# A change to a kernel

A Trainium2 kernel in Tile for eight cores. Each change is traced through the code before it is run; then its result is given, and at the end why.

## The inputs

From the reference program:

~~~python
D_MODEL = 1024
BATCH = 1
SEQ = 1024
DEPTH = 1
CHUNK = 64
D_MIX = D_MODEL
D_CONV = D_MIX // 2
CONV_GROUPS = 8
CONV_WIDTH = 31
HEAD_DIM = 64
N_HEADS = (D_MIX - D_CONV) // HEAD_DIM
N_KV = 2
GROUP = N_HEADS // N_KV
WINDOW = 128
WINDOW_CHUNKS = WINDOW // CHUNK
IN_COLS = 2 * D_CONV + N_HEADS * HEAD_DIM + 2 * N_KV * HEAD_DIM
N_EXPERTS = 32
TOP_K = 4
D_FF = D_MODEL
SWIGLU_LIMIT = 7.0
SWIGLU_ALPHA = 1.702
EXPERT_BLOCK = 128
EPS = 1e-5
kernel_name = "hybrid_conformer_swa_sink_moe_block"
_drawn_inputs = setup_float32
def setup_float32(seed: int = 0) -> dict:
    key = jax.random.key(0)
    ks = jax.random.split(key, 20)
    f32 = jnp.float32
    nrm = lambda k, shape, s: jax.random.normal(k, shape, f32) * s
    return {
        "x": nrm(ks[0], (BATCH, SEQ, D_MODEL), 1.0),
        "norm1_g": 1.0 + nrm(ks[1], (D_MODEL,), 0.02),
        "w_in": nrm(ks[2], (D_MODEL, IN_COLS), D_MODEL ** -0.5),
        "conv_w": nrm(ks[3], (CONV_WIDTH, D_CONV), CONV_WIDTH ** -0.5),
        "conv_b": nrm(ks[4], (D_CONV,), 0.02),
        "conv_ln_g": 1.0 + nrm(ks[5], (D_CONV,), 0.02),
        "conv_ln_b": nrm(ks[6], (D_CONV,), 0.02),
        "q_norm_g": 1.0 + nrm(ks[7], (HEAD_DIM,), 0.02),
        "k_norm_g": 1.0 + nrm(ks[8], (HEAD_DIM,), 0.02),
        "sinks": nrm(ks[9], (N_HEADS,), 1.0),
        "w_out": nrm(ks[10], (D_MIX, D_MODEL), D_MIX ** -0.5),
        "norm2_g": 1.0 + nrm(ks[11], (D_MODEL,), 0.02),
        "router_w": nrm(ks[12], (D_MODEL, N_EXPERTS), D_MODEL ** -0.5),
        "router_b": nrm(ks[13], (N_EXPERTS,), 0.01),
        "w1": nrm(ks[14], (N_EXPERTS, D_MODEL, 2 * D_FF), D_MODEL ** -0.5),
        "b1": nrm(ks[15], (N_EXPERTS, 2 * D_FF), 0.02),
        "w2": nrm(ks[16], (N_EXPERTS, D_FF, D_MODEL), D_FF ** -0.5),
        "b2": nrm(ks[17], (N_EXPERTS, D_MODEL), 0.02),
    }
def setup_float32(seed=0):
    import zlib
    import numpy as np
    out = dict(_drawn_inputs(seed))
    spreads = {}
    factors = {'q_norm_g': 6.055, 'k_norm_g': 3.577, 'sinks': 4.121, 'b1': 5.498, 'b2': 6.289}
    for name, (base, spread) in spreads.items():
        noise = np.random.default_rng([zlib.crc32(name.encode()), seed]).standard_normal(out[name].shape)
        drawn = base * np.exp(spread * noise) if base else spread * noise
        out[name] = __import__('jax').numpy.asarray(drawn.astype(out[name].dtype))
    for name, factor in factors.items():
        out[name] = (out[name] * factor).astype(out[name].dtype)
    return out
def setup_inputs():
    return {k: jnp.asarray(v).astype(jnp.bfloat16) for k, v in setup_float32(0).items()}
~~~

## The kernel

This version passes the check below. Parts that the changes do not touch are left out, as marked.

~~~python
import numpy as np
import ml_dtypes
import concourse.bass as bass
from concourse import mybir
from concourse.libnrt import PhysicalAddress, get_dma_mask_from_physical
from concourse.replica_groups import logical_to_physical_core_id
BF = mybir.dt.bfloat16
F32 = mybir.dt.float32
U32 = mybir.dt.uint32
I32 = mybir.dt.int32
ET = mybir.EngineType
AF = mybir.ActivationFunctionType
OP = mybir.AluOpType
AX = mybir.AxisListType
GROUPS = [list(range(8))]
EPS = 1e-5
W = 32
NE = 4
def input_shard_spec():
    return {}
def kernel(tc, ins, outs):
    nc = tc.nc
    out = outs[0]
    PS = bass.MemoryType.PSUM
    V, S, P, T, G = nc.vector, nc.scalar, nc.sync, nc.tensor, nc.gpsimd
# ... lines 26 to 41 left out
    with ExitStack() as es:
        big = es.enter_context(tc.tile_pool(name="big", bufs=1))
        wk = es.enter_context(tc.tile_pool(name="wk", bufs=1))
        pa = es.enter_context(tc.tile_pool(name="pa", bufs=5, space=PS))
        pcp = es.enter_context(tc.tile_pool(name="pcp", bufs=1, space=PS))
        pt = es.enter_context(tc.tile_pool(name="pt", bufs=2, space=PS))
        def bank():
            return pa.tile([128, 512], F32, name="bank")
        def tbank():
            return pt.tile([128, 1024], BF, name="tbank")
        es.enter_context(tc.manual_schedule(engines={ET.PE, ET.Activation, ET.DVE, ET.SP}))
        front = es.enter_context(ExitStack())
        front.enter_context(tc.manual_schedule(engines={ET.Pool}))
        K48 = 49152
        R0 = K48 + 24576
        R1 = K48 + 32768
        F = 2 * K48
        D = 3 * K48
        M = 3 * K48 + 32768
        r0 = [R0]
        def early(shape, dtype, name):
            n = int(np.prod(shape[1:])) * (4 if dtype in (F32, U32, I32) else 2)
            t = big.tile(shape, dtype, name=name, offset=r0[0])
            r0[0] += (n + 31) // 32 * 32
            assert r0[0] <= R0 + 8192
            return t
        xb = big.tile([128, 1024], BF, name="xb", offset=M)
        xa = big.tile([128, 1024], BF, name="xa", offset=F + 30720)
        w_qkv = [big.tile([128, 2, 768], BF, name=f"w_qkv{i}", offset=F + 3072 * i) for i in range(4)]
        w_cv = [big.tile([128, 4, 1024], BF, name=f"w_cv{i}", offset=F + 12288 + 8192 * i) for i in range(2)]
        w_o = [big.tile([128, 4, 1024], BF, name=f"w_o{i}", offset=F + 32768 + 8192 * i) for i in range(2)]
        win = ins["w_in"].rearrange("(k p) f -> p k f", p=128)
        wout = ins["w_out"].rearrange("(k p) f -> p k f", p=128)
        cb = wk.tile([128, 512], BF, name="cb")
# ... lines 76 to 87 left out
        flag = wk.tile([64, 1], F32, name="flag")
# ... lines 89 to 106 left out
        lngb = big.tile([128, 2, 512], BF, name="lngb", offset=M + 14336)
# ... lines 108 to 113 left out
        b2t = big.tile([32, 1024], BF, name="b2t", offset=M + 16384)
# ... lines 115 to 118 left out
        for e in range(NE):
            base = (e % 3) * K48
            w1t.append([big.tile([128, 2048], BF, name=f"w1_{e}_{k}", offset=base + 4096 * k) for k in range(8)])
            w2t.append([big.tile([128, 2, 1024], BF, name=f"w2_{e}_{k}", offset=base + 32768 + 4096 * k) for k in range(4)])
        gate = [None]
        def gated(load):
            if gate[0] is not None:
                tc.add_manual_dep(load.ins, gate[0].ins.name,
                                  mybir.DependencyInfo(mybir.DependencyClass.Sync, mybir.DependencyReason.DATA),
                                  reason="the exchange goes before the later experts' weights")
        def load_w1(e, ks=range(8)):
            src1 = ins["w1"][bass.ds(pid * 4 + e, 1)].rearrange("o (k p) f -> p (o k) f", p=128)
            for k in ks:
                gated(P.dma_start(out=w1t[e][k][:], in_=src1[:, k, :]))
        def load_w2(e):
            src2 = ins["w2"][bass.ds(pid * 4 + e, 1)].rearrange("o (k p) f -> p (o k) f", p=128)
            for k in range(4):
                gated(P.dma_start(out=w2t[e][k][:], in_=src2[:, 2 * k:2 * k + 2, :]))
        g2b = big.tile([128, 1024], BF, name="g2b", offset=M + 12288)
        P.dma_start(out=g2b[:], in_=ins["norm2_g"][:].rearrange("(r c) -> r c", r=1).partition_broadcast(128))
        load_w1(0)
        load_w2(0)
        load_w1(1, range(4))
        nhalf = wk.tile([128, 16], F32, name="nhalf")
        V.memset(nhalf[:], -0.5)
        onesf = big.tile([128, 128], F32, name="onesf", offset=D + 32256)
# ... lines 145 to 147 left out
        oi = wk.tile([1, 9, 4], I32, name="oi")
        V.memset(oi[:], 0)
        xls, xgs, sgs = [], [], []
        for lst, nme in ((xls, "xl"), (xgs, "xg"), (sgs, "sg")):
            for i in range(3 if nme == "xl" else 2):
                t = wk.tile([128, 256], BF, name=f"{nme}{i}")
                V.memset(t[:], 0.0)
                lst.append(t)
        yc = wk.tile([128, 2, 4, 256], BF, name="yc")
        V.memset(yc[:], 0.0)
        vA = wk.tile([128, 82], F32, name="vA")
        vB = early([128, 124], BF, "vB")
        g1m = wk.tile([128, 8], F32, name="g1m")
        uh = big.tile([128, 8, 192], BF, name="uh", offset=R1)
        ul = big.tile([128, 8, 192], BF, name="ul", offset=R1 + 3072)
        uc = big.tile([128, 8, 160], BF, name="uc", offset=R1 + 6144)
        junk = big.tile([128, 1024], BF, name="junk", offset=F + 28672)
        wm = tbank()
        for i in range(16):
            T.transpose(wm[:, (i % 8) * 128:(i % 8 + 1) * 128], cb[:, 0:128], ident)
        tb0 = tbank()
        for k in range(8):
            T.transpose(tb0[:, k * 128:(k + 1) * 128], xb[:, k * 128:(k + 1) * 128], ident)
# ... lines 171 to 175 left out
        tg = pcp.tile([128, 512], F32, name="pc")
        T.matmul(tg[:, 0:8], lhsT=rowsA[0:8, :], rhs=ident[0:8, 0:8], start=True, stop=True)
        V.tensor_scalar(out=g1m[:], in0=tg[:, 0:8], scalar1=-1.0, scalar2=None, op0=OP.add)
        tb1 = tbank()
        for k in range(8):
            T.transpose(tb1[:, k * 64:(k + 1) * 64], xa[0:64, k * 128:(k + 1) * 128], ident[0:64, 0:64])
# ... lines 182 to 190 left out
        e2 = wk.tile([128, 2], F32, name="e2")
        ms = wk.tile([128, 2], F32, name="ms")
        rab = wk.tile([128, 2], F32, name="rab")
# ... lines 194 to 199 left out
        diag = big.tile([128, 4, 31, 128], BF, name="diag", offset=D)
# ... lines 201 to 204 left out
        def taps(eng, ct, t0):
            tn = min(4, 31 - t0)
            if eng is S:
                for t in range(t0, t0 + tn):
                    S.activation(out=diag[:, ct, t, :], in_=ident, func=AF.Copy, scale=vBf[:, t * 4 + ct:t * 4 + ct + 1])
                return
            eng.tensor_tensor(out=diag[:, ct, t0:t0 + tn, :], in0=ident.unsqueeze(1).to_broadcast([128, tn, 128]),
                              in1=vB3[:, ct, t0:t0 + tn].unsqueeze(2).to_broadcast([128, tn, 128]), op=OP.mult)
        dgb = big.tile([128, 128], F32, name="dgb", offset=D + 31744)
# ... lines 214 to 226 left out
        for p in onG[:9]:
            taps(G, *p)
        pskB, pskA, psq = bank(), bank(), bank()
        for c in range(4):
            for grp in range(2):
                for i, u in enumerate((uh, ul)):
                    for kk in range(2):
                        k = 2 * c + kk
                        f = dict(start=(i == 0 and k == 0), stop=(i == 1 and k == 7))
                        if grp == 0:
                            T.matmul(pskB[:, 0:256], lhsT=u[:, k, 64:192], rhs=w_qkv[c][:, kk, 512:768], **f)
                            T.matmul(pskA[:, 0:256], lhsT=u[:, k, 0:128], rhs=w_qkv[c][:, kk, 512:768], **f)
                        else:
                            T.matmul(psq[:, 0:512], lhsT=u[:, k, 64:192], rhs=w_qkv[c][:, kk, 0:512], **f)
        tbv = tbank()
        T.transpose(tbv[:, 0:82], rowsA[:], ident[0:82, 0:82])
        V.tensor_copy(vA[:], tbv[:, 0:82])
        g2T = vA[:, 8:16]
        gqk = wk.tile([64, 1], F32, name="gqk")
# ... lines 246 to 248 left out
        b1l = wk.tile([128, 64], F32, name="b1l")
        V.tensor_scalar(out=b1l[:], in0=vA[:, 16:80], scalar1=1.0, scalar2=None, op0=OP.add)
        pb = pcp.tile([128, 512], F32, name="pc")
# ... lines 252 to 255 left out
        ssq = wk.tile([128, 12], F32, name="ssq")
        sq = big.tile([128, 512], F32, name="sq", offset=M + 10240)
        sq2 = big.tile([128, 256], F32, name="sq2", offset=R1 + 15104)
        rq = wk.tile([128, 12], F32, name="rq")
        qn = big.tile([128, 8, 64], F32, name="qn", offset=R1 + 9984)
        kn = big.tile([128, 2, 2, 64], F32, name="kn", offset=R1 + 12032)
# ... lines 262 to 274 left out
        for i, (ps, r) in enumerate(((pskA, ra), (pskB, rb))):
# ... lines 276 to 279 left out
        for i, ps in enumerate((pskA, pskB)):
            V.tensor_tensor(out=kn[:, i], in0=ps[:, 0:128].rearrange("p (h d) -> p h d", d=64),
                            in1=rq[:, 8 + 2 * i:10 + 2 * i].unsqueeze(2).to_broadcast([128, 2, 64]), op=OP.mult)
        z = big.tile([128, 4, 160], BF, name="z", offset=R1 + 8704)
        kT = big.tile([64, 2, 2, 128], F32, name="kT", offset=R1 + 4096)
        qT = big.tile([64, 2, 8, 64], F32, name="qT", offset=R1)
        rb2 = rbh[:].unsqueeze(1).to_broadcast([128, 2, 160])
        gss = [big.tile([128, 2, 160], F32, name=f"gs{cp}", offset=F + 9216 + 1280 * cp) for cp in range(2)]
        def conv_in(cp):
            pv, pg = bank(), bank()
            for part, ps in ((1, pg), (0, pv)):
                for c2 in range(2):
                    col = part * 512 + (cp * 2 + c2) * 128
                    for k in range(8):
                        T.matmul(ps[:, c2 * 160:(c2 + 1) * 160], lhsT=w_cv[k // 4][:, k % 4, col:col + 128], rhs=uc[:, k, :],
                                 start=(k == 0), stop=(k == 7))
            return pv, pg
        def gate_a(cp, pg):
            V.tensor_tensor(out=gss[cp][:], in0=pg[:, 0:320].rearrange("p (c t) -> p c t", c=2), in1=rb2, op=OP.mult)
            S.activation(out=gss[cp][:], in_=gss[cp][:], func=AF.Tanh)
        def gate_b(cp, pv):
            V.scalar_tensor_tensor(out=gss[cp][:], in0=gss[cp][:], scalar=1.0, in1=rb2, op0=OP.add, op1=OP.mult)
            V.tensor_tensor(out=z[:, cp * 2:cp * 2 + 2, :], in0=gss[cp][:], in1=pv[:, 0:320].rearrange("p (c t) -> p c t", c=2), op=OP.mult)
# ... lines 303 to 307 left out
        pv1, pg1 = conv_in(1)
        tk = bank()
        for i in range(4):
            T.transpose(tk[0:64, i * 128:(i + 1) * 128], kn[:, i // 2, i % 2, :], identf[:])
        S.activation(out=kT[:].rearrange("p a g c -> p (a g c)"), in_=tk[0:64, 0:512], func=AF.Copy, scale=gqk[:])
        for hh in range(2):
            tq = bank()
            for h in range(4):
                T.transpose(tq[0:64, h * 128:(h + 1) * 128], qn[:, hh * 4 + h, :], identf[:])
            dst = qT[:, :, hh * 4:(hh + 1) * 4, :].rearrange("p c h t -> p h c t")
            src = tq[0:64, :].rearrange("p (h c t) -> p h c t", h=4, c=2)
            if hh == 0:
                S.activation(out=dst, in_=src, func=AF.Copy)
                gate_a(1, pg1)
# ... lines 322 to 324 left out
        mx = wk.tile([128, 2, 4], F32, name="mx")
        nmx = wk.tile([128, 2, 4], F32, name="nmx")
        den = wk.tile([128, 2, 4], F32, name="den")
        esk = wk.tile([128, 2, 4], F32, name="esk")
        ex = big.tile([128, 2, 4, 128], BF, name="ex", offset=R1 + 13056)
        pn = big.tile([128, 2, 4, 128], BF, name="pn", offset=R1 + 6144)
        pT = big.tile([128, 2, 4, 128], BF, name="pT", offset=R1 + 9984)
        mixT = big.tile([128, 8, 128], BF, name="mixT", offset=M + 2048)
        scs = [bank(), bank()]
        for c in range(2):
            for hp in range(4):
# ... lines 336 to 355 left out
        st = wk.tile([128, 4, 6], F32, name="st")
        mv = wk.tile([128, 2], F32, name="mv")
        rl = wk.tile([128, 1], F32, name="rl")
        pc = pcp.tile([128, 512], F32, name="pc")
        def conv(ct):
            acc = pc[:, ct * 128:(ct + 1) * 128] if ct < 3 else pc3[:, 0:128]
            T.matmul(acc, lhsT=ones[0:1, :], rhs=cvb[:, ct * 128:(ct + 1) * 128], start=True, stop=False)
            for tap in range(31):
                T.matmul(acc, lhsT=z[:, ct, 2 + tap:130 + tap], rhs=diag[:, ct, tap, :],
                         start=False, stop=(tap == 30))
        pc3 = bank()
        for ct in range(3):
            conv(ct)
        for c in range(2):
            tb = tbank()
            for hp in range(4):
                T.transpose(tb[:, hp * 128:(hp + 1) * 128], pn[:, c, hp, :], ident)
            S.activation(out=pT[:, c].rearrange("p a b -> p (a b)"), in_=tb[:, 0:512], func=AF.Copy)
        for ct in range(3):
            V.bn_stats(out=st[:, ct, :], in_=pc[:, ct * 128:(ct + 1) * 128])
# ... lines 376 to 381 left out
        for c in range(2):
            ov = bank()
            ovs.append(ov)
            for hp in range(4):
                T.matmul(ov[:, hp * 128:(hp + 1) * 128], lhsT=vv[c][:, hp // 2, :, :], rhs=pT[:, c, hp, :], start=True, stop=True)
            for h2 in range(2):
                S.activation(out=mixT[h2 * 64:(h2 + 1) * 64, 4:8, c * 64:(c + 1) * 64],
                             in_=ov[h2 * 64:(h2 + 1) * 64, :].rearrange("p (h a t) -> p h a t", h=4, a=2)[:, :, h2, :], func=AF.Copy)
        ph = [bank(), bank()]
        for n in range(2):
            T.matmul(ph[n][:], lhsT=ident, rhs=xb[:, n * 512:(n + 1) * 512], start=True, stop=False)
# ... lines 393 to 395 left out
        y1 = big.tile([128, 512], F32, name="y1", offset=F)
        th = big.tile([128, 512], F32, name="th", offset=F + 2048)
        zs = big.tile([128, 512], BF, name="zs", offset=F + 4096)
# ... lines 399 to 405 left out
        for i, v_ in enumerate(hv):
            V.scalar_tensor_tensor(out=zs[:, v_], in0=th[:, v_], scalar=1.0, in1=y1[:, v_], op0=OP.add, op1=OP.mult)
            tbz = tbank()
            for c2 in range(2):
                ct = 2 * i + c2
# ... lines 411 to 415 left out
        h = big.tile([128, 1024], F32, name="h", offset=M + 4096)
        hT = big.tile([128, 8, 128], F32, name="hT", offset=F + 5120)
        vn = big.tile([128, 1024], BF, name="vn", offset=M + 8192)
        vcols = [slice(0, 512), slice(512, 768), slice(768, 1024)]
        vall = [big.tile([128, 8, v_.stop - v_.start], BF, name=f"vall{v_.start}", offset=D + 16 * v_.start) for v_ in vcols]
        msg = wk.tile([128, 32], BF, name="msg")
        msga = wk.tile([128, 8, 4], BF, name="msga")
# ... lines 423 to 425 left out
        def to_all(i, dst, src, **how):
            how = how or dict(repeat="R p f -> S p R f")
            to_wait.append((cc.sems[i], cc.remote_dma_broadcast_einops(dst, src, remote_sem=cc.sems[i], **how), dst))
        ss2 = wk.tile([128, 2], F32, name="ss2")
        r2 = wk.tile([128, 1], F32, name="r2")
# ... lines 431 to 437 left out
        for n in range(2):
            ps = bank()
            for k in range(4):
                T.transpose(ps[:, k * 128:(k + 1) * 128], h[:, (n * 4 + k) * 128:(n * 4 + k + 1) * 128], identf[:])
# ... lines 442 to 448 left out
        for i in range(2):
            to_all(i, vall[i][:], vn[:, vcols[i]])
        pl = bank()
        for k in range(8):
            T.matmul(pl[:, 0:32], lhsT=hT[:, k, :], rhs=rwf[:, k, :], start=(k == 0), stop=(k == 7))
# ... lines 454 to 459 left out
        i8f = early([128, 8], F32, "i8f")
        V.tensor_copy(i8f[:], i8[:])
        oh = early([128, 32, 4], F32, "oh")
        V.tensor_tensor(out=oh[:], in0=iota.unsqueeze(2).to_broadcast([128, 32, 4]),
                        in1=i8f[:, 0:4].unsqueeze(1).to_broadcast([128, 32, 4]), op=OP.is_equal)
        mskb = early([128, 32], BF, "mskb")
        with nc.allow_low_precision("0 or 1"):
            V.tensor_reduce(out=mskb[:], in_=oh[:], axis=AX.X, op=OP.add)
        pr = bank()
        T.matmul(pr[:, 0:32], lhsT=tri, rhs=mskb[:], start=True, stop=True)
        rk = early([128, 32], F32, "rk")
        V.tensor_scalar(out=rk[:], in0=mskb[:], scalar1=-1000.0, scalar2=1000.0, op0=OP.mult, op1=OP.add)
        gate[0] = V.tensor_tensor(out=msg[:], in0=rk[:], in1=pr[:, 0:32], op=OP.add)
        to_all(3, msga[:], msg[:].rearrange("p (s f) -> p s f", f=4), rearrange="R p S f -> S p R f")
        to_all(2, vall[2][:], vn[:, vcols[2]])
        for sem, inc, dst in to_wait:
            cc.wait_inc(sem, inc, acquire=[dst])
        gb.close()
        ge = early([128, 32], F32, "ge")
        nm = wk.tile([128, 1], F32, name="nm")
        V.tensor_scalar(out=nm[:], in0=m8[:, 0:1], scalar1=-1.0, scalar2=None, op0=OP.mult)
        S.activation(out=ge[:], in_=lg[:], func=AF.Exp, bias=nm[:])
        gm = early([128, 32], F32, "gm")
        gs = wk.tile([128, 1], F32, name="gsum")
        V.scalar_tensor_tensor(out=gm[:], in0=ge[:], scalar=1.0, in1=mskb[:], op0=OP.mult, op1=OP.mult, accum_out=gs[:])
        V.reciprocal(out=gs[:], in_=gs[:])
        gt = wk.tile([128, 32], BF, name="gt")
        V.tensor_scalar(out=gt[:], in0=gm[:], scalar1=gs[:], scalar2=None, op0=OP.mult)
        key = wk.tile([1, 32], F32, name="key")
        pcnt = bank()
        T.matmul(pcnt[0:1, 0:32], lhsT=ones[:, 0:1], rhs=mskb[:], start=True, stop=True)
        wmb = pcp.tile([128, 512], F32, name="pc")
        for i in range(5):
            T.matmul(wmb[:], lhsT=ident, rhs=cb[:], start=True, stop=True)
        V.scalar_tensor_tensor(out=key[:], in0=pcnt[0:1, 0:32], scalar=float(W), in1=cb[0:1, 257:289], op0=OP.is_gt, op1=OP.mult)
        top = wk.tile([1, 16], F32, name="top")
        ov = wk.tile([1, 18], I32, name="ov")
        V.max(out=top[:, 0:8], in_=key[:])
        V.tensor_copy(ov[:, 0:1], top[:, 0:1])
        S.activation(out=sgs[0][:, 0:1], in_=nhalf[:, 0:1], func=AF.Sigmoid)
        load_w1(1, range(4, 8))
        load_w2(1)
        XC = 3 * K48 + 16384
        def overflow():
            spot = [XC + 8192]
            def late(shape, dtype, name):
                n = int(np.prod(shape[1:])) * (4 if dtype in (F32, U32, I32) else 2)
                t = big.tile(shape, dtype, name=name, offset=spot[0])
                spot[0] += (n + 31) // 32 * 32
                assert spot[0] <= XC + 16384
                return t
            worst = nc.values_load(ov[0:1, 0:1], min_val=0, max_val=32, skip_runtime_bounds_check_because="1 + an expert's index, or 0")
            WX = 128 - W
            with tc.If(worst > 0):
                V.match_replace(out=key[:], in_to_replace=top[:, 0:8], in_values=key[:], imm_value=0.0)
                V.max(out=top[:, 8:16], in_=key[:])
                V.tensor_copy(ov[:, 0:16], top[:])
                V.tensor_scalar(out=top[:], in0=top[:], scalar1=0.5, scalar2=None, op0=OP.is_gt)
                nov = late([1, 1], F32, "nov")
                V.tensor_reduce(out=nov[:], in_=top[:], axis=AX.X, op=OP.add)
                V.tensor_copy(ov[:, 16:17], nov[:])
                times = nc.values_load(ov[0:1, 16:17], min_val=1, max_val=16, skip_runtime_bounds_check_because="512 / 33 < 16")
                with tc.For_i(0, times, 1) as it:
                    e1 = nc.values_load(ov[0:1, bass.ds(it, 1)], engines=[ET.SP, ET.DVE], min_val=1, max_val=32,
                                        skip_runtime_bounds_check_because="1 + an expert's index")
                    ex_ = e1 - 1
                    wa = [big.tile([128, 2048], BF, name=f"wa{k}", offset=F + 4096 * k) for k in range(8)]
                    wb = [big.tile([128, 2, 1024], BF, name=f"wb{k}", offset=F + 32768 + 4096 * k) for k in range(4)]
                    b1r = late([16, 128], BF, "b1r")
                    P.dma_start(out=b1r[:], in_=ins["b1"][bass.ds(ex_, 1), :].rearrange("o (r c) -> (o r) c", c=128))
                    srca = ins["w1"][bass.ds(ex_, 1)].rearrange("o (k p) f -> p (o k) f", p=128)
                    srcb = ins["w2"][bass.ds(ex_, 1)].rearrange("o (k p) f -> p (o k) f", p=128)
                    for k in range(8):
                        P.dma_start(out=wa[k][:], in_=srca[:, k, :])
                    for k in range(4):
                        P.dma_start(out=wb[k][:], in_=srcb[:, 2 * k:2 * k + 2, :])
                    tb = tbank()
                    T.transpose(tb[:, 0:16], b1r[:], ident[0:16, 0:16])
                    b1x = late([128, 16], F32, "b1x")
                    V.tensor_copy(b1x[:], tb[:, 0:16])
                    V.tensor_scalar(out=b1x[:, 8:16], in0=b1x[:, 8:16], scalar1=1.0, scalar2=None, op0=OP.add)
                    pk = late([128, WX], BF, "pk")
                    V.tensor_tensor(out=pk[:], in0=cb[:, 256 + W:384], in1=msg[:, bass.ds(ex_, 1)].to_broadcast([128, WX]), op=OP.is_equal)
                    pkg = late([128, WX], BF, "pkg")
                    V.tensor_tensor(out=pkg[:], in0=pk[:], in1=gt[:, bass.ds(ex_, 1)].to_broadcast([128, WX]), op=OP.mult)
                    over = spot[0]
                    vo = late([128, 1024], BF, "vo")
                    for v_, va in zip(vcols, vall):
                        V.tensor_copy(vo[:, v_].unsqueeze(1), va[:, bass.ds(pidv, 1), :])
                    xx = late([128, 8, WX], BF, "xx")
                    for hh in range(2):
                        ps = bank()
                        for k in range(4):
                            T.matmul(ps[:, k * WX:(k + 1) * WX], lhsT=vo[:, (hh * 4 + k) * 128:(hh * 4 + k + 1) * 128], rhs=pk[:], start=True, stop=True)
                        V.tensor_copy(xx[:, hh * 4:hh * 4 + 4, :], ps[:, 0:4 * WX].rearrange("p (k w) -> p k w", k=4))
                    ax = late([128, 8, WX], BF, "ax")
                    xgx, xlx, sgx = (late([128, WX], BF, n_) for n_ in ("xgx", "xlx", "sgx"))
                    for j in range(8):
                        ps = bank()
                        for part in range(2):
                            for k in range(8):
                                T.matmul(ps[:, part * 256:part * 256 + WX], lhsT=wa[k][:, part * 1024 + j * 128:part * 1024 + (j + 1) * 128],
                                         rhs=xx[:, k, :], start=(k == 0), stop=(k == 7))
                        V.tensor_scalar(out=xgx[:], in0=ps[:, 0:WX], scalar1=b1x[:, j:j + 1], scalar2=7.0, op0=OP.add, op1=OP.min)
                        S.activation(out=sgx[:], in_=xgx[:], func=AF.Sigmoid, scale=1.702)
                        V.tensor_scalar(out=xlx[:], in0=ps[:, 256:256 + WX], scalar1=b1x[:, 8 + j:9 + j], scalar2=8.0, op0=OP.add, op1=OP.min)
                        V.scalar_tensor_tensor(out=xlx[:], in0=xlx[:], scalar=-6.0, in1=xgx[:], op0=OP.max, op1=OP.mult)
                        V.tensor_tensor(out=ax[:, j, :], in0=sgx[:], in1=xlx[:], op=OP.mult)
                    tb = tbank()
                    T.transpose(tb[0:WX, 0:128], pkg[:], ident)
                    ct_ = late([WX, 128], BF, "ct_")
                    S.activation(out=ct_[:], in_=tb[0:WX, 0:128], func=AF.Copy)
                    yx = big.tile([WX, 1024], BF, name="yx", offset=over)
                    for n in range(2):
                        ps = bank()
                        for j in range(8):
                            T.matmul(ps[0:WX, :], lhsT=ax[:, j, :], rhs=wb[j // 2][:, j % 2, n * 512:(n + 1) * 512], start=(j == 0), stop=(j == 7))
                        S.activation(out=yx[:, n * 512:(n + 1) * 512], in_=ps[0:WX, :], func=AF.Copy)
                        ps = bank()
                        T.matmul(ps[:], lhsT=ct_[:], rhs=yx[:, n * 512:(n + 1) * 512], start=True, stop=True)
                        V.tensor_tensor(out=h[:, n * 512:(n + 1) * 512], in0=ps[:], in1=h[:, n * 512:(n + 1) * 512], op=OP.add)
        sel = big.tile([128, 32, W], BF, name="sel", offset=M + 12288)
        xc = [[big.tile([128, 4, 256], BF, name=f"xc{e}{hh}", offset=XC + 4096 * e + 2048 * hh) for hh in range(2)] for e in range(2)]
        actc = big.tile([128, 8, 256], BF, name="actc", offset=M + 8192)
        ys = big.tile([128, 2, 4, 2, 8, 16], BF, name="ys", offset=M + 12288)
        mlt = wk.tile([128, 8, 4], BF, name="mlt")
        pick = wk.tile([128, NE, 8, W], BF, name="pick")
        def offsets():
            V.tensor_scalar(out=mlt[:], in0=msga[:], scalar1=float(W), scalar2=None, op0=OP.is_lt)
            po = bank()
            for s in range(8):
                T.matmul(po[0:1, 4 * s:32].rearrange("p (a b) -> p a b", b=4), lhsT=ones[:, 0:1],
                         rhs=mlt[:, s, :].unsqueeze(1).to_broadcast([128, 8 - s, 4]), start=(s == 0), stop=(s == 7))
            pick_one(0)
            V.tensor_copy(oi[:, 1:8, :].rearrange("p a b -> p (a b)"), po[0:1, 0:28])
            V.tensor_scalar(out=oi[:, 8, :], in0=po[0:1, 28:32], scalar1=16.0, scalar2=None, op0=OP.max)
        def pick_one(e):
            V.tensor_tensor(out=pick[:, e], in0=iota.unsqueeze(1).to_broadcast([128, 8, W]),
                            in1=msga[:, :, e:e + 1].to_broadcast([128, 8, W]), op=OP.is_equal)
        bounds = dict(min_val=0, max_val=256 - W, skip_runtime_bounds_check_because="sums of at most 7 counts clamped to 32")
        nb = dict(min_val=16, max_val=256, skip_runtime_bounds_check_because="sum of 8 counts clamped to 32")
        PEt, At, Vt = ET.PE, ET.Activation, ET.DVE
        offs, sr = {}, {}
        ysends = []
        def dyn(ap, et, e):
            return ap.shape_from_register(sr[et, e])
        def load_offs(e):
            _, offs[e] = nc.values_load_multi_w_load_instructions(oi[0:1, 0:8, e], engines=[Vt, At], **bounds)
        def vtok(s, k):
            i = 0 if k < 4 else k // 2 - 1
            c = k * 128 - vcols[i].start
            return vall[i][:, s, c:c + 128]
        def gather_mm(e, b):
            s0, k0 = 4 * (b // 2), 4 * (b % 2)
            ps = bank()
            for i in range(4):
                for k in range(4):
                    T.matmul(ps[:, i * 128 + k * 32:i * 128 + (k + 1) * 32], lhsT=vtok(s0 + i, k0 + k),
                             rhs=pick[:, e, s0 + i, :], start=True, stop=True)
            return ps
        def gather_out(e, b, ps):
            for i in range(4):
                dst = xc[e][b % 2][:, :, bass.ds(offs[e][4 * (b // 2) + i], W)]
                src = ps[:, i * 128:(i + 1) * 128].rearrange("p (k w) -> p k w", k=4)
                if b % 2 == 0:
                    V.tensor_copy(dst, src)
                else:
                    S.activation(out=dst, in_=src, func=AF.Copy)
        def spread(e, half, srcs, eng=None):
            for s in srcs:
                (S.copy if eng is S else V.tensor_copy)(ys[:, half, :, :, s, :],
                              yc[:, half, :, bass.ds(offs[e][s], W)].rearrange("p k (h r) -> p k h r", h=2))
        def w1_mm(e, j):
            ps = bank()
            for part in range(2):
                col = part * 1024 + j * 128
                for k in range(8):
                    T.matmul(dyn(ps[:, part * 256:(part + 1) * 256], PEt, e), lhsT=w1t[e][k][:, col:col + 128],
                             rhs=dyn(xc[e][k // 4][:, k % 4, :], PEt, e), start=(k == 0), stop=(k == 7))
            return ps
        def act_a(e, j, ps):
            bc = 16 + e * 16 + j
            V.tensor_scalar(out=dyn(xgs[j % 2][:], Vt, e), in0=dyn(ps[:, 0:256], Vt, e), scalar1=vA[:, bc:bc + 1], scalar2=7.0, op0=OP.add, op1=OP.min)
            S.activation(out=dyn(xls[j % 3][:], At, e), in_=dyn(ps[:, 256:512], At, e), func=AF.Identity, bias=b1l[:, e * 16 + 8 + j:e * 16 + 9 + j])
        def act_b(e, j):
            xl, xg, sg = xls[j % 3], xgs[j % 2], sgs[j % 2]
            S.activation(out=sg[:], in_=xg[:], func=AF.Sigmoid, scale=1.702)
            V.tensor_scalar(out=xl[:], in0=xl[:], scalar1=8.0, scalar2=-6.0, op0=OP.min, op1=OP.max)
        def act_m(e, j):
            xl, xg = xls[j % 3], xgs[j % 2]
            V.tensor_tensor(out=xl[:], in0=xl[:], in1=xg[:], op=OP.mult)
        def act_c(e, j):
            V.tensor_tensor(out=actc[:, j, :], in0=sgs[j % 2][:], in1=xls[j % 3][:], op=OP.mult)
        def give_back(e, cols=slice(0, 1024), sem=None):
            sem = cc.sems[e if sem is None else sem]
            inc = cc.remote_dma_broadcast_einops(yr[e][:, :, cols], ysends[e][:, :, cols], remote_sem=sem,
                                                 rearrange="R (S r) f c -> S (R r) f c")
            return lambda: cc.wait_inc(sem, inc, acquire=[yr[e][:, :, cols]])
        if True:
            offsets()
# ... lines 660 to 664 left out
            def length(eng, et, e):
                if et not in nvs:
                    _, nvs[et] = nc.values_load_multi_w_load_instructions(oi[0:1, 8, :], engines=[et], **nb)
                eng.move_shape([eng.shape_register(e)], [[(1, nvs[et][e])]])
                sr[et, e] = eng.shape_register(e)
                if et != PEt:
                    eng.move_shape([eng.shape_register(4 + e)], [[(1, nvs[et][e]), (256, 2)]])
                    sr[et, e, 2] = eng.shape_register(4 + e)
            for eng, et in ((V, Vt), (T, PEt), (S, At)):
                length(eng, et, 0)
            for e in range(1, NE):
                length(T, PEt, e)
            cT = big.tile([128, 8, 8, 16], BF, name="cT", offset=M + 2048)
            def choose():
                V.tensor_tensor(out=sel[:], in0=iota.unsqueeze(1).to_broadcast([128, 32, W]),
                                in1=msg[:].unsqueeze(2).to_broadcast([128, 32, W]), op=OP.is_equal)
                sel4 = sel[:].rearrange("p (R e) (h r) -> p h e R r", e=4, h=2)
                gth3 = gt[:].rearrange("p (R e) -> p e R", e=4)
                for hh in range(2):
                    G.tensor_tensor(out=cT[:, hh * 4:(hh + 1) * 4, :, :], in0=sel4[:, hh],
                                    in1=gth3.unsqueeze(3).to_broadcast([128, 4, 8, 16]), op=OP.mult)
            def w2_piece(e, p):
                ps = bank()
                for i in range(2):
                    d = 2 * p + i
# ... lines 690 to 699 left out
            def rows(e, half, both=False):
                if half == 0:
                    ysends.append(big.tile([128, 2, 1024], BF, name=f"ysend{e}", offset=XC + 4096 * e))
                cols = slice(half * 512, (half + 1) * 512)
                tb = tbank()
                tbs = [tb, tbank()] if both else [tb, tb]
                for hh in range(2):
                    for k in range(4):
                        T.transpose(tbs[hh][:, hh * 512 + k * 128:hh * 512 + (k + 1) * 128],
                                    ys[:, half, k, hh].rearrange("p s r -> p (s r)"), ident)
                if both:
                    S.activation(out=ysends[e][:, 0, cols], in_=tbs[0][:, 0:512], func=AF.Copy)
                    V.tensor_copy(ysends[e][:, 1, cols], tbs[1][:, 512:1024])
                else:
                    S.activation(out=ysends[e][:, :, cols], in_=tb[:].rearrange("p (h c) -> p h c", h=2), func=AF.Copy)
            yr = []
            def combine_early(n):
                T.matmul(pf[n][:], lhsT=gT[:], rhs=b2t[:, n * 512:(n + 1) * 512], start=True, stop=False)
                for e in range(2):
                    for hh in range(2):
                        T.matmul(pf[n][:], lhsT=cmb[:, hh * 4 + e, :], rhs=yr[e][:, hh, n * 512:(n + 1) * 512], start=False, stop=False)
            for e in range(NE):
                for j in range(8):
                    ps = w1_mm(e, j)
                    act_a(e, j, ps)
                    if j > 0:
                        act_b(e, j - 1)
                    if j > 1:
                        act_c(e, j - 2)
                    if j > 0:
                        act_m(e, j - 1)
                    if j < 2 and e > 0:
                        spread(e - 1, 1, range(4 * j, 4 * j + 4))
                    if j == 1 and e + 1 < NE:
                        pick_one(e + 1)
                    if j == 2 and e + 1 < NE:
                        load_offs(e + 1)
                    if j == 3 and e + 1 < NE:
                        length(V, Vt, e + 1)
                        length(S, At, e + 1)
                    if j == 3 and e == 0:
                        overflow()
                        front.close()
                        load_w1(2)
                        load_w2(2)
                        xc += [[big.tile([128, 4, 256], BF, name=f"xc{i}{hh}", offset=XC + 4096 * i + 2048 * hh) for hh in range(2)] for i in (2, 3)]
                    if j == 4 and e == 0:
                        choose()
                act_b(e, 7)
                act_c(e, 6)
                act_m(e, 7)
                act_c(e, 7)
                if e == 0:
                    cmb = big.tile([128, 8, 128], BF, name="cmb", offset=M)
                    tb = tbank()
                    for f in range(8):
                        T.transpose(tb[:, f * 128:(f + 1) * 128], cT[:, f, :, :].rearrange("p a b -> p (a b)"), ident)
                    S.activation(out=cmb[:].rearrange("p a b -> p (a b)"), in_=tb[:], func=AF.Copy)
                    gT = wk.tile([32, 128], BF, name="gT")
                    tb = tbank()
                    T.transpose(tb[0:32, 0:128], gt[:], ident)
                    S.activation(out=gT[:], in_=tb[0:32, 0:128], func=AF.Copy)
                if e > 0:
                    rows(e - 1, 0)
                    rows(e - 1, 1)
                if e == 3:
                    back = [give_back(2)]
                    for wait in front_back:
                        wait()
                if e + 1 < NE:
                    for b in range(4):
                        gather_out(e + 1, b, gather_mm(e + 1, b))
                for p in range(4):
                    if e == 3 and p == 2:
                        spread(3, 0, range(8))
                    w2_piece(e, p)
                    if e < 3 and p == 2:
                        spread(e, 0, range(8))
                    if e == 3 and p == 2:
                        rows(3, 0)
                        back.append(give_back(3, slice(0, 512), 3))
                    if e == 3 and p == 3:
                        spread(3, 1, range(5, 8), S)
                        spread(3, 1, range(5))
                        pf = [bank(), bank()]
                        combine_early(0)
                        rows(3, 1, True)
                        back.append(give_back(3, slice(512, 1024), 4))
                        combine_early(1)
                if e == 0:
                    load_w1(3)
                    load_w2(3)
                if e == 1:
                    every = [big.tile([128, 8, 512], BF, name=f"every{n}", offset=K48 + 16384 + 8192 * n) for n in range(2)]
                    yr = [big.tile([128, 2, 1024], BF, name=f"yr{i}", offset=K48 + 4096 * i) for i in range(NE)]
                if e == 2:
                    rb = es.enter_context(ExitStack())
                    cc = rb.enter_context(tc.collective(replica_groups=GROUPS, shared_outs=[t[:] for t in yr + every], sems=7))
                    front_back = [give_back(0), give_back(1)]
            for wait in back:
                wait()
        outv = out[0].rearrange("(r p) f -> p r f", p=128)
        obs = []
        for n in range(2):
            for hh in range(2):
                T.matmul(pf[n][:], lhsT=cmb[:, hh * 4 + 2, :], rhs=yr[2][:, hh, n * 512:(n + 1) * 512], start=False, stop=False)
        for n in range(2):
            for hh in range(2):
                T.matmul(pf[n][:], lhsT=cmb[:, hh * 4 + 3, :], rhs=yr[3][:, hh, n * 512:(n + 1) * 512], start=False, stop=(hh == 1))
            ob = big.tile([128, 512], BF, name=f"ob{n}", offset=3 * K48 + 1024 * n)
            V.tensor_tensor(out=ob[:], in0=pf[n][:], in1=h[:, n * 512:(n + 1) * 512], op=OP.add)
            obs.append(ob)
            for arm in tc.SwitchCoreId([ET.Pool], n=128):
                rank = arm.logical % 8
                first = arm.logical - rank
                if rank:
                    to = PhysicalAddress.from_phys(logical_to_physical_core_id(first, 0), node_id=arm.node_id_4)
                    cc.remote_dma(every[n][:, rank, :], ob[:], remote_sem=cc.sems[5 + n], pid=to.pnc, routing_id=to.rid,
                                  dma_engine_mask=get_dma_mask_from_physical(arm.pa.phys, to.phys))
                else:
                    total = sum(get_dma_mask_from_physical(logical_to_physical_core_id(first + r, 0), arm.pa.phys).bit_count()
                                for r in range(1, 8))
                    cc.wait_inc(cc.sems[5 + n], total, acquire=[every[n][:]])
        rb.close()
        with tc.If(pid == 0):
            for n in range(2):
                P.dma_start(out=outv[:, 0:1, n * 512:(n + 1) * 512], in_=obs[n][:].unsqueeze(1))
                P.dma_start(out=outv[:, 1:8, n * 512:(n + 1) * 512], in_=every[n][:, 1:8, :])
~~~

## The check

Each version is built for the chip and then run in the instruction-level simulator with its race detector on. The run must end, and the outputs must be finite and agree with the reference within bounds. A version can fail by a data race, a semaphore race, a deadlock, NaN or inf, wrong values, a read of memory that it has not written, or a refusal by the build. The simulator fills memory that was never written with NaN and refuses most reads of bytes that still belong to an earlier tile. Tile gives a tile its slot at its first write; tiles of one tag take their slots in the order in which the code first writes them, while other ready work may be reordered; a deadlock over slots is found when the kernel is built.

## Change 1, to the kernel above

~~~diff
--- before.py
+++ after.py
@@ -497,16 +497,19 @@
         V.max(out=top[:, 0:8], in_=key[:])
         V.tensor_copy(ov[:, 0:1], top[:, 0:1])
         S.activation(out=sgs[0][:, 0:1], in_=nhalf[:, 0:1], func=AF.Sigmoid)
+        front.close()
         load_w1(1, range(4, 8))
         load_w2(1)
+        load_w1(2)
+        load_w2(2)
         XC = 3 * K48 + 16384
         def overflow():
-            spot = [XC + 8192]
+            spot = [XC]
             def late(shape, dtype, name):
                 n = int(np.prod(shape[1:])) * (4 if dtype in (F32, U32, I32) else 2)
                 t = big.tile(shape, dtype, name=name, offset=spot[0])
                 spot[0] += (n + 31) // 32 * 32
-                assert spot[0] <= XC + 16384
+                assert spot[0] <= XC + 8192
                 return t
             worst = nc.values_load(ov[0:1, 0:1], min_val=0, max_val=32, skip_runtime_bounds_check_because="1 + an expert's index, or 0")
             WX = 128 - W
@@ -579,7 +582,7 @@
                         T.matmul(ps[:], lhsT=ct_[:], rhs=yx[:, n * 512:(n + 1) * 512], start=True, stop=True)
                         V.tensor_tensor(out=h[:, n * 512:(n + 1) * 512], in0=ps[:], in1=h[:, n * 512:(n + 1) * 512], op=OP.add)
         sel = big.tile([128, 32, W], BF, name="sel", offset=M + 12288)
-        xc = [[big.tile([128, 4, 256], BF, name=f"xc{e}{hh}", offset=XC + 4096 * e + 2048 * hh) for hh in range(2)] for e in range(2)]
+        xc = [[big.tile([128, 4, 256], BF, name=f"xc{e}{hh}", offset=XC + 4096 * e + 2048 * hh) for hh in range(2)] for e in range(NE)]
         actc = big.tile([128, 8, 256], BF, name="actc", offset=M + 8192)
         ys = big.tile([128, 2, 4, 2, 8, 16], BF, name="ys", offset=M + 12288)
         mlt = wk.tile([128, 8, 4], BF, name="mlt")
@@ -737,12 +740,6 @@
                     if j == 3 and e + 1 < NE:
                         length(V, Vt, e + 1)
                         length(S, At, e + 1)
-                    if j == 3 and e == 0:
-                        overflow()
-                        front.close()
-                        load_w1(2)
-                        load_w2(2)
-                        xc += [[big.tile([128, 4, 256], BF, name=f"xc{i}{hh}", offset=XC + 4096 * i + 2048 * hh) for hh in range(2)] for i in (2, 3)]
                     if j == 4 and e == 0:
                         choose()
                 act_b(e, 7)
@@ -786,6 +783,7 @@
                         rows(3, 1, True)
                         back.append(give_back(3, slice(512, 1024), 4))
                         combine_early(1)
+                        overflow()
                 if e == 0:
                     load_w1(3)
                     load_w2(3)
~~~

### Trace

1. The hunks in order.
   - Hunk 1: `front.close()`, `load_w1(2)` and `load_w2(2)` move up beside expert 1's loads. They touch F..F+49152, the SP queue and the Pool scheduling mode. `late` now starts at XC and is capped at XC+8192.
   - Hunk 2: `xc` is made for all four experts at once, XC..XC+16384.
   - Hunk 3: the block at `j == 3 and e == 0` goes.
   - Hunk 4: `overflow()` runs at e=3, p=3, after `combine_early(1)`. It touches tags `bank` and `tbank`, F, XC, `h`, `vall`, `msg`, `gt`, `key`, `top` and `ov`.

2. Addresses: K48=49152, F=98304, D=147456, XC=D+16384=163840, M=D+32768=180224. XC+16384 equals M, so the four `xc` pairs end exactly at M. `vall` pieces start at D, D+8192 and D+12288 and are 8192, 4096 and 4096 bytes, ending exactly at XC. Neither `xc` nor `late` reaches `vall`.

3. Does the early load of expert 2 destroy live bytes in F? Printed tenants are `w_qkv`, `w_cv`, `junk`, `xa`, `w_o`, `gss`, `y1`, `th`, `zs` and `hT` (F+5120..9216). The last printed reader is `T.matmul(pl[:, 0:32], lhsT=hT[:, k, :], ...)`, written before the loads. Tile tracks write-after-read on the tiles, so each load waits for its predecessor. The loads are also gated on `gate[0]`, already set. `wa` and `wb` no longer come between: formerly they used F before expert 2's weights, now after them. SP carries nothing that expert 0 needs behind these loads; expert 1's remaining weights precede them. This place is sound.

4. Is F free when `overflow()` runs? `w1t[2]` is last read by `w1_mm(2, 7)`; the name in `w2t[2]` belongs to `w2_piece(2, 3)`, whose body is partly left out. Both precede e=3 in PE order. Expert 3 has e % 3 = 0, so its weights lie at 0..49152, while `yr` and `every` lie at K48..K48+32768. The DMA into `wa[0]` therefore follows dead readers, and the released tiles give the wait.

5. Sizes of `late`, in bytes: nov 32, b1r 256, b1x 64, pk 192, pkg 192 (`over` = XC+736), vo 2048, xx 1536, ax 1536, three of 192 = 576, ct_ 256. Sum 6688, under 8192, so the assert holds. `yx` covers 2048 bytes at `over`, exactly `vo`; `vo` is last read while forming `xx`, before `yx` is written.

6. What do XC..XC+8192 hold at that time? First `xc[0]` and `xc[1]`, then `ysend0` and `ysend1`. `xc[1]` is read until expert 1's last `w1_mm`; `rows(1, ...)` writes `ysend1` at e=2. `give_back(0)` and `give_back(1)` send these at the end of e=2, and `for wait in front_back: wait()` runs at e=3 before the gathers and pieces. `ysend2` and `ysend3`, possibly still in flight, lie at XC+8192..XC+16384, outside `late`.

7. Do those waits prove that the outgoing reads of `ysend0/1` ended? `cc.wait_inc(sem, inc, acquire=[yr[e]...])` speaks of arrivals in `yr`, so it is not that proof by itself. The sends are instructions that read `ysends[e]`; the tile cannot be released before all accessors finish, and a `late` tile over it takes the release. The same reuse occurs with `vn` (M+8192), source of `to_all`, under `actc` (M+8192). That earlier reuse follows `gb.close()`, while this one precedes `rb.close()`, so it is weaker evidence. The release dependency is what closes it.

8. `xc[2]` and `xc[3]` are created earlier. Who writes them before the first read? `gather_out(e + 1, b, ...)` at the ends of e=1 and e=2, as before. No slot is taken at the `tile()` call. `xc[3]` is last read by `w1_mm(3, 7)`; `ysend3` is written by `rows(3, 0)` at p=2, later on. Only the list construction differs.

9. PSUM slots: five in tag `bank`. At the call `pf[0]` and `pf[1]` are live and were first written by `combine_early(0)` and `(1)`. `overflow` takes 2 + 8 + 4 = 14 banks per trip, each with its reader inside the branch: V in the `xx` and `j` loops, S or V in the `n` loop. Would the fourth new bank demand a `pf` slot, whose last read is after the branch? Tile allocates from a free pool, so three slots circulate: `ps` of j=0 is released after the `xlx` instruction, and j=7 likewise. In the `n` loop at most two are live. The two `tbank` slots held by `rows(3, 1, True)` are released by its S and V copies.

10. `pf` accumulation groups stay open over the branch. The Trainium skill's PSUM page says a starting matmul clears written-bits over its own 2 KiB bank only. Branch matmuls with `start=True` are in other banks, so `pf` keeps its sums. The later `yr[2]` and `yr[3]` matmuls, with start=False, add as intended.

11. Values: `overflow` adds into `h`, and the next printed reader of `h` is `V.tensor_tensor(out=ob[:], in0=pf[n][:], in1=h[...])`, after the branch. `vall` must still be whole: its overlay `ob` at D is first written after that. `msg`, `gt`, `key`, `top` and `ov` are `wk` tiles under their own names, with no printed later writer. The Python names `h`, `ov` and `ident` are not rebound in printed lines before the call.

12. Does the branch strand a cross-core wait? All sends, `give_back(2)` and both halves of expert 3, are written before it, and it contains no collective wait. A core that loops there only delays its own later waits. Each `For_i` back edge is a barrier among one core's engines. Running it with `rb` open is new; the Trainium skill does not say anything of that, and printed lines show no loop instruction touching `cc.sems`.

13. Closing `front` earlier frees Pool from written order sooner. Printed Pool work after it is `choose`'s multiplies, which were after the close before as well, and the collective operations. Data dependencies order them. Register loads for `worst` now occur with Pool unscheduled by hand; the final `tc.If(pid == 0)` also runs that way. Lines 660 to 664 are left out.

14. Weighing: no fault follows from the printed lines. The riskiest new access is the `late` writes over `ysend0/1` with the collective still open; the send's read of `ysends[e][:, :, cols]` in `give_back` holds the tile until it completes. Next comes the loop inside the open collective. The version is expected to pass, with a modest chance of a refusal there.

Verdict before the run: it passes the check (chance of passing: 73 in 100).

### Result

The version deadlocked.

~~~text
concourse.bass_interp.DeadlockException: Deadlock detected!
Tile bank_2794 (needed by I-2723, BassTileConditionalBlock from kernel.py::516) is waiting for a slot of tag 'bank' (without tag= or offset=, a tile's tag is its name) of pool 'pa' (bufs=5); only 2 of that tag's slots are held (by bank_2691, bank_2692), but this control-flow block can't start until as many are free as its body uses.
If the tiles on a line above must be live at the same time, raise bufs= for their tag or give some of them another tag.
Core 0, ins I-3020, InstMatmult from kernel.py::803 deadlocked waiting for instruction I-2723, BassTileConditionalBlock from kernel.py::516 to start in instruction I-3020
Core 0, ins I-3021, InstMatmult from kernel.py::803 deadlocked waiting for instruction I-3020, InstMatmult from kernel.py::803 to start in instruction I-3021
Core 0, ins I-3022, InstMatmult from kernel.py::803 deadlocked waiting for instruction I-3021, InstMatmult from kernel.py::803 to start in instruction I-3022
Core 0, ins I-3024, InstMatmult from kernel.py::806 deadlocked waiting for instruction I-3021, InstMatmult from kernel.py::803 to start in instruction I-3024
Core 0, ins I-3024, InstMatmult from kernel.py::806 deadlocked waiting for instruction I-3023, InstMatmult from kernel.py::803 to start in instruction I-3024
Core 0, ins I-3025, InstMatmult from kernel.py::806 deadlocked waiting for instruction I-3024, InstMatmult from kernel.py::806 to start in instruction I-3025
Core 0, ins I-3027, InstTensorTensor from kernel.py::808 deadlocked waiting for instruction I-3003, InstTensorTensor from kernel.py::583 to complete in instruction I-3027
Core 0, ins I-3027, InstTensorTensor from kernel.py::808 deadlocked waiting for instruction I-3025, InstMatmult from kernel.py::806 to complete in instruction I-3027
Core 0, ins I-3027, InstTensorTensor from kernel.py::808 deadlocked waiting for instruction I-
~~~

## Trying a fix

The message says that the block at line 516, `with tc.If(worst > 0):`, cannot start until as many `bank` slots are free as its body uses; two of five are held, by bank_2691 and bank_2692. These are the two `pf` tiles, written by `combine_early` and last read by the output adds after the block. The body calls `bank()` 14 times, against the three slots left. Step 9 counted only tiles live together. The matmuls at 803 wait for the block, so `pf` is never released. `overflow()` after `combine_early(1)` set this off; the message is cut. A repair must run the block before `pf` is first written. Placing it after the last `give_back` keeps every send ahead of the branch, so `combine_early(0)` moves below it too.

~~~diff
--- before.py
+++ after.py
@@ -779,10 +779,10 @@
                         spread(3, 1, range(5, 8), S)
                         spread(3, 1, range(5))
+                        rows(3, 1, True)
+                        back.append(give_back(3, slice(512, 1024), 4))
+                        overflow()
                         pf = [bank(), bank()]
                         combine_early(0)
-                        rows(3, 1, True)
-                        back.append(give_back(3, slice(512, 1024), 4))
                         combine_early(1)
-                        overflow()
                 if e == 0:
                     load_w1(3)
~~~

At the block every earlier `bank` tile has its reader written before it, so all five slots can be released. Both `tbank` slots free after the two copies of `rows(3, 1, True)`. `pf` then takes slots after the branch, and its accumulation is no longer open across it. The early weight loads stay. The remaining risk is the second fault the deadlock may hide: the loop inside the open collective, or `late` over the sent `ysend0` and `ysend1`. That is smaller than the cured fault. Chance of passing: 75 in 100.

The patched version passed the check.

The run confirms that the block starts once it stands before `pf`; the patched version was not run on a chip. The patch cures the fault for the check, giving up `combine_early(0)` ahead of `rows(3, 1, True)`. The try says its place "keeps every send ahead of the branch", yet `cc.remote_dma(every[n][:, rank, :], ...)` follows it. Nor "must" the block precede `pf`: a body needing at most three slots would also fit. That every earlier `bank` tile has its reader written before the block rests, for `w2_piece`, on lines 690 to 699, which are left out.

## Why change 1 failed

The rule comes from the message: a control-flow block cannot start until as many slots of a tag are free as its body uses. How Tile turns the body's calls of `bank()` into that requirement is not printed; three free slots were too few.

In the first kernel the call stood at `j == 3 and e == 0`, before `pf` existed and after `act_a` had been issued on the current bank, so nothing had to hold a bank across the block.

On a chip. The build stops while the instructions are being ordered, so no program exists and nothing reaches a chip.

The trace in hindsight. Step 9 reached the right place and closed it wrongly. With "Tile allocates from a free pool, so three slots circulate" it treated tiles inside the branch like straight-line ones, released one at a time.

Unchecked was how Tile handles `with tc.If(worst > 0):`. The block is scheduled as one unit, so its slots must be available before it starts. The printed order of `pf = [bank(), bank()]`, `overflow()` and the `ob` add, beside `bufs=5`, showed two tiles held across that unit.

Step 14 carried this on: it ranked the `ysend0/1` reuse as riskiest and did not mention the banks. The patched version keeps that reuse with the collective open, and it passed.

Step 6 says that `for wait in front_back: wait()` "runs at e=3 before the gathers and pieces". By default `cc.wait_inc` executes nothing and later accesses of the acquired buffers wait, and at e=3 there are no gathers, because `if e + 1 < NE:` is false. Step 12 is wrong that all sends are written before the branch: `cc.remote_dma(every[n][:, rank, :], ob[:], ...)` comes after it. A core that loops there therefore also delays what core 0 receives in `every`, not only its own waits. The byte sum 6688 in step 5 recounts correctly.

To carry over. When a conditional or loop block is moved to a point where tiles of a tag are live across it, check the slots then free against what the block's body uses, since it needs them before it starts and cannot count on tiles read only after it.
